# A change to a kernel

A Trainium2 kernel in Tile for eight cores. Each change is traced through the code before it is run; then its result is given, and at the end why.

## The inputs

From the reference program:

~~~python
D_MODEL = 1024
BATCH = 1
SEQ = 512
DEPTH = 1
PLE_DIM = 256
MOBA_HEADS = 8
MOBA_HEAD_DIM = D_MODEL // 16
MOBA_WIDTH = MOBA_HEADS * MOBA_HEAD_DIM
MOBA_BLOCK = 256
MOBA_TOPK = 3
MOBA_Q_CHUNK = 64
RET_HEADS = 4
RET_HEAD_DIM = D_MODEL // 8
RET_WIDTH = RET_HEADS * RET_HEAD_DIM
RET_CHUNK = 256
MIX_WIDTH = MOBA_WIDTH + RET_WIDTH
IN_PROJ_WIDTH = 3 * MOBA_WIDTH + 4 * RET_WIDTH
SEQ_PAD_MULTIPLE = 256
D_FF = 2816
CONV_WIDTH = 3
RMS_EPS = 1e-6
GN_EPS = 1e-5
kernel_name = "hymba_moba_retnet_convffn_ple"
_drawn_inputs = setup_float32
def setup_float32(seed: int = 0) -> dict:
    key = jax.random.key(0)
    ks = jax.random.split(key, 17)
    f32 = jnp.float32
    def nrm(k, shape, scale):
        return jax.random.normal(k, shape, f32) * scale
    def gain(k, shape):
        return 1.0 + 0.02 * jax.random.normal(k, shape, f32)
    return {
        "x": nrm(ks[0], (BATCH, SEQ, D_MODEL), 1.0),
        "p": nrm(ks[1], (DEPTH, BATCH, SEQ, PLE_DIM), 1.0),
        "attn_norm": gain(ks[2], (DEPTH, D_MODEL)),
        "w_in": nrm(ks[3], (DEPTH, D_MODEL, IN_PROJ_WIDTH), D_MODEL ** -0.5),
        "ret_norm": gain(ks[4], (DEPTH, RET_WIDTH)),
        "w_out": nrm(ks[5], (DEPTH, MIX_WIDTH, D_MODEL), MIX_WIDTH ** -0.5),
        "ffn_norm": gain(ks[6], (DEPTH, D_MODEL)),
        "w_up": nrm(ks[7], (DEPTH, D_MODEL, D_FF), D_MODEL ** -0.5),
        "w_gate": nrm(ks[8], (DEPTH, D_MODEL, D_FF), D_MODEL ** -0.5),
        "conv_w": nrm(ks[9], (DEPTH, CONV_WIDTH, D_FF), CONV_WIDTH ** -0.5),
        "conv_b": nrm(ks[10], (DEPTH, D_FF), 0.01),
        "w_down": nrm(ks[11], (DEPTH, D_FF, D_MODEL), D_FF ** -0.5),
        "ple_norm": gain(ks[12], (DEPTH, D_MODEL)),
        "w_ple": nrm(ks[13], (DEPTH, PLE_DIM, D_MODEL), PLE_DIM ** -0.5),
        "w_ple_gate": nrm(ks[14], (DEPTH, D_MODEL, D_MODEL), D_MODEL ** -0.5),
        "final_norm": gain(ks[15], (D_MODEL,)),
    }
def setup_float32(seed=0):
    import zlib
    import numpy as np
    out = dict(_drawn_inputs(seed))
    spreads = {}
    factors = {'attn_norm': 3.098,
     'ret_norm': 7.192,
     'ffn_norm': 10.718,
     'conv_b': 31.787,
     'ple_norm': 200.0,
     'final_norm': 23.374,
     'p': 6.569,
     'w_ple': 6.536,
     'w_ple_gate': 8.0}
    for name, (base, spread) in spreads.items():
        noise = np.random.default_rng([zlib.crc32(name.encode()), seed]).standard_normal(out[name].shape)
        drawn = base * np.exp(spread * noise) if base else spread * noise
        out[name] = __import__('jax').numpy.asarray(drawn.astype(out[name].dtype))
    for name, factor in factors.items():
        out[name] = (out[name] * factor).astype(out[name].dtype)
    return out
def setup_inputs():
    return {k: jnp.asarray(v).astype(jnp.bfloat16) for k, v in setup_float32(0).items()}
~~~

## The kernel

This version passes the check below.

~~~python
import math
import numpy as np
from concourse import mybir, bass
ALL = ("core_a", "core_b", "hbm")
F32, F16, BF = mybir.dt.float32, mybir.dt.float16, mybir.dt.bfloat16
I32 = mybir.dt.int32
ACT = mybir.ActivationFunctionType
ALU = mybir.AluOpType
AX = mybir.AxisListType
ENG = mybir.EngineType
S, D, NC = 512, 1024, 8
NH = 2
T = S // NH
RC = T // NC
NR = NH * RC
FF = 2816 // NC
MT = ((0, 128), (128, 128), (256, 96))
GROUP = [list(range(8))]
def input_shard_spec():
    return {
        "w_up": (None, None, ALL),
        "w_gate": (None, None, ALL),
        "w_down": (None, ALL, None),
        "conv_w": (None, None, ALL),
        "conv_b": (None, ALL),
    }
def kernel(tc, ins, outs):
    nc = tc.nc
    V, A, G, PE, SP = nc.vector, nc.scalar, nc.gpsimd, nc.tensor, nc.sync
    out = outs[0]
    x = ins["x"][0]
    w_in = ins["w_in"][0]
    head = np.zeros((8, 128, 2), np.float32)
    for c in range(8):
        head[c, :, 0] = 2.0 ** -(c + 1)
        head[c, :, 1] = math.log1p(-(2.0 ** (-5 - c // 2)))
    head_d = nc.inline_tensor(head, name="head_consts")
    stack = []
    def enter(cm):
        stack.append(cm)
        return cm.__enter__()
    sb = enter(tc.tile_pool(name="sb", bufs=1))
    wk = enter(tc.tile_pool(name="wk", bufs=2))
    pq = enter(tc.tile_pool(name="pq", bufs=8, space=bass.MemoryType.PSUM))
    def psum(shape, dt=F32):
        return pq.tile(shape, dt, name="p")
    pid = SP.partition_id()
    enter(tc.manual_schedule(engines={ENG.PE, ENG.Activation, ENG.DVE, ENG.SP}))
    A.preload_act_table_set("natural_log_exp_and_others")
    xx2 = [sb.tile([128, 2, D], BF, name=f"x{i}", tag=f"big{i}") for i in range(2)]
    xt = [xx2[i // 2][:, i % 2, :] for i in range(4)]
    for i in range(4):
        SP.dma_start(out=xt[i], in_=x[128 * i:128 * i + 128, :])
    vec = sb.tile([32, 128], BF, name="vec")
    for j, n in enumerate(("attn_norm", "ffn_norm", "ple_norm", "final_norm")):
        src = ins[n][0] if n != "final_norm" else ins[n]
        A.dma_start(out=vec[8 * j:8 * j + 8, :], in_=src.rearrange("(k p) -> k p", p=128))
    headc = sb.tile([128, 2], F32, name="headc")
    SP.dma_start(out=headc[:], in_=head_d[bass.ds(pid, 1), :, :].rearrange("a p c -> (a p) c"))
    def wcols(dst, off, n):
        return SP.dma_start(out=dst, in_=w_in[:, bass.ds(off, n)].rearrange("(k p) c -> p k c", p=128))
    pair = (pid // 2) * 128
    own = pid * 64
    oth = (pid // 2) * 256 + 64 - pid * 64
    wmqk = sb.tile([128, 8, 128], BF, name="wmqk")
    wrqk = sb.tile([128, 8, 256], BF, name="wrqk")
    wv = sb.tile([128, 8, 192], BF, name="wv")
    wgt = sb.tile([128, 8, 64], BF, name="wgt")
    wcols(wmqk[:, :, 0:64], own, 64)
    wcols(wmqk[:, :, 64:128], own + 512, 64)
    wcols(wrqk[:, :, 0:128], pair + 1536, 128)
    wcols(wrqk[:, :, 128:256], pair + 2048, 128)
    wcols(wv[:, :, 0:64], own + 1024, 64)
    wcols(wv[:, :, 64:128], own + 2560, 64)
    wcols(wv[:, :, 128:192], oth + 2560, 64)
    wcols(wgt[:], own + 3072, 64)
    gret = sb.tile([128, 1], BF, name="gret")
    SP.dma_start(out=gret[64:128, :], in_=ins["ret_norm"][0, bass.ds(own, 64)].rearrange("(p o) -> p o", o=1))
    xo = sb.tile([NR, D], BF, name="xo")
    for h in range(NH):
        SP.dma_start(out=xo[RC * h:RC * h + RC, :], in_=x[bass.ds(pid * RC + T * h, RC), :])
    wo = sb.tile([128, 8, D], BF, name="wo")
    for q in range(2):
        for p0 in (0, 64):
            SP.dma_start(out=wo[p0:p0 + 64, 4 * q:4 * q + 4, :],
                         in_=ins["w_out"][0, 8 * p0 + 256 * q:8 * p0 + 256 * q + 256, :].rearrange("(r p) n -> p r n", p=64))
    cvr = sb.tile([4, FF], BF, name="cvr")
    SP.dma_start(out=cvr[0:3, :], in_=ins["conv_w"][0])
    SP.dma_start(out=cvr[3:4, :], in_=ins["conv_b"][:, :])
    wu = sb.tile([128, 8, FF], BF, name="wu")
    wg = sb.tile([128, 8, FF], BF, name="wg")
    late = []
    for q in range(2):
        late.append(SP.dma_start(out=wu[:, 4 * q:4 * q + 4, :],
                    in_=ins["w_up"][0, 512 * q:512 * q + 512, :].rearrange("(k p) c -> p k c", p=128)))
    for q in range(2):
        SP.dma_start(out=wg[:, 4 * q:4 * q + 4, :],
                     in_=ins["w_gate"][0, 512 * q:512 * q + 512, :].rearrange("(k p) c -> p k c", p=128))
    wd = sb.tile([128, 3, D], BF, name="wd")
    SP.dma_start(out=wd[:, 0:2, :], in_=ins["w_down"][0, 0:256, :].rearrange("(k p) n -> p k n", p=128))
    SP.dma_start(out=wd[0:96, 2, :], in_=ins["w_down"][0, 256:352, :])
    po = sb.tile([NR, 256], BF, name="po")
    for h in range(NH):
        SP.dma_start(out=po[RC * h:RC * h + RC, :], in_=ins["p"][0, 0, bass.ds(pid * RC + T * h, RC), :])
    wp = sb.tile([128, 2, D], BF, name="wp")
    SP.dma_start(out=wp[:], in_=ins["w_ple"][0].rearrange("(k p) n -> p k n", p=128))
    wpg = sb.tile([128, 8, D], BF, name="wpg")
    for q in range(4):
        SP.dma_start(out=wpg[:, 2 * q:2 * q + 2, :],
                     in_=ins["w_ple_gate"][0, 256 * q:256 * q + 256, :].rearrange("(k p) n -> p k n", p=128))
    ones16 = sb.tile([128, 128], F16, name="ones16")
    V.memset(ones16[:], 1.0)
    id16 = sb.tile([128, 128], F16, name="id16")
    G.affine_select(id16[:], ones16[:], [[-1, 128]], ALU.is_equal, 0.0, base=0, channel_multiplier=1)
    idb = sb.tile([128, 128], BF, name="idb")
    V.tensor_copy(idb[:], id16[:])
    onesb = sb.tile([128, 128], BF, name="onesb")
    V.memset(onesb[:], 1.0)
    cst = sb.tile([128, 3], F32, name="cst")
    V.memset(cst[:, 0:1], 1e-6)
    V.memset(cst[:, 1:2], 1e-5)
    V.memset(cst[:, 2:3], -0.5 * math.log(128.0))
    eps6, eps5, lns = cst[:, 0:1], cst[:, 1:2], cst[:, 2:3]
    diff = sb.tile([128, 512], F32, name="diff", tag="big2")
    G.iota(diff[:], [[1, 512]], base=0, channel_multiplier=-1, allow_small_or_imprecise_dtypes=True)
    gps = psum([128, 32], BF)
    PE.transpose(gps[:], vec[:], idb[0:32, 0:32])
    gT = sb.tile([128, 32], F32, name="gT")
    V.tensor_copy(gT[:], gps[:])
    def gbc(j, n=RC):
        return gT[:, 8 * j:8 * j + 8].unsqueeze(2).to_broadcast([128, 8, n])
    decay = sb.tile([128, 512], F32, name="decay")
    alibi = sb.tile([128, 512], F16, name="alibi")
    def tables_act():
        dect = sb.tile([128, 512], F32, name="dect", tag="big3")
        A.activation(dect[:], diff[:], ACT.Exp, scale=headc[:, 1:2], bias=lns)
        G.affine_select(decay[:], dect[:], [[1, 512]], ALU.is_ge, 0.0, base=0, channel_multiplier=-1)
    def tables_dve():
        alt = sb.tile([128, 512], F16, name="alt")
        V.tensor_scalar(alt[:], diff[:], -384.0, headc[:, 0:1], ALU.add, ALU.mult)
        G.affine_select(alibi[:], alt[:], [[-1, 512]], ALU.is_ge, -60000.0, base=384, channel_multiplier=1)
    cw = sb.tile([128, 3, 4], F32, name="cw")
    def conv_consts():
        cps = psum([128, 3, 4], BF)
        for m, (c0, cn) in enumerate(MT):
            PE.transpose(cps[0:cn, m, :], cvr[:, c0:c0 + cn], idb[0:4, 0:4])
        V.tensor_copy(cw[:, 0:2, :], cps[:, 0:2, :])
        V.tensor_copy(cw[0:96, 2, :], cps[0:96, 2, :])
    hT = sb.tile([128, 8, S], F16, name="hT")
    rs1 = sb.tile([128, 4], F32, name="rs1")
    ss1 = sb.tile([128, 4], F32, name="ss1")
    def norm_sq(i, eng):
        junk = wk.tile([128, D], BF, name="junk")
        if eng is A:
            A.activation(junk[:], xt[i], ACT.Square, scale=1.0 / 32, accum_out=ss1[:, i:i + 1])
        else:
            V.scalar_tensor_tensor(junk[:], xt[i], 1.0 / D, xt[i], ALU.mult, ALU.mult,
                                   accum_out=ss1[:, i:i + 1])
    def norm_rs(i):
        A.activation(rs1[:, i:i + 1], ss1[:, i:i + 1], ACT.Ln, bias=eps6)
        A.activation(rs1[:, i:i + 1], rs1[:, i:i + 1], ACT.Exp, scale=-0.5)
    def norm_t(i, act_half=False):
        dg = wk.tile([128, 128], F16, name="dg")
        V.tensor_scalar(dg[:], id16[:], rs1[:, i:i + 1], None, ALU.mult)
        for kk in range(2):
            ps = psum([128, 4, 128])
            for k in range(4):
                kc = 4 * kk + k
                PE.matmul(ps[:, k, :], xt[i][:, 128 * kc:128 * kc + 128], dg[:], start=True, stop=True)
            if kk == 0 or not act_half:
                V.tensor_tensor(hT[:, 4 * kk:4 * kk + 4, 128 * i:128 * i + 128], ps[:],
                                gT[:, 4 * kk:4 * kk + 4].unsqueeze(2).to_broadcast([128, 4, 128]), ALU.mult)
            else:
                for k in range(4):
                    A.activation(hT[:, 4 + k, 128 * i:128 * i + 128], ps[:, k, :], ACT.Copy,
                                 scale=gT[:, 4 + k:5 + k])
    xoT = sb.tile([128, 8, NR], F32, name="xoT")
    peT = sb.tile([128, 8, NR], F32, name="peT")
    def own_rows():
        ps = psum([128, 8, NR], BF)
        for k in range(8):
            PE.transpose(ps[:, k, :], xo[:, 128 * k:128 * k + 128], idb[0:NR, 0:NR])
        A.activation(xoT[:], ps[:], ACT.Copy)
    def ple_part():
        ps = psum([128, 2, NR], BF)
        for k in range(2):
            PE.transpose(ps[:, k, :], po[:, 128 * k:128 * k + 128], idb[0:NR, 0:NR])
        pT = sb.tile([128, 2, NR], BF, name="pT")
        V.tensor_copy(pT[:], ps[:])
        ps2 = psum([128, 8, NR])
        for m in range(8):
            for k in range(2):
                PE.matmul(ps2[:, m, :], wp[:, k, 128 * m:128 * m + 128], pT[:, k, :], start=(k == 0), stop=(k == 1))
        A.activation(peT[:], ps2[:], ACT.Copy, scale=0.5)
    qT = sb.tile([64, S], F16, name="qT")
    kT = sb.tile([64, S], F16, name="kT")
    rqT = sb.tile([128, S], F16, name="rqT")
    rkT = sb.tile([128, S], F16, name="rkT")
    sgT = sb.tile([128, S], F32, name="sgT")
    vv = [sb.tile([128, 192], F16, name=f"vv{i}") for i in range(4)]
    def hs(h):
        return slice(T * h, T * h + T)
    def proj_qk(h):
        ps = psum([128, T])
        for k in range(8):
            PE.matmul(ps[:], wmqk[:, k, :], hT[:, k, hs(h)], start=(k == 0), stop=(k == 7))
        A.activation(qT[:, hs(h)], ps[0:64, :], ACT.Copy, scale=0.125)
        V.tensor_copy(kT[:, hs(h)], ps[64:128, :])
    def proj_r(h):
        for j, dst in ((0, rqT), (1, rkT)):
            ps = psum([128, T])
            for k in range(8):
                PE.matmul(ps[:], wrqk[:, k, 128 * j:128 * j + 128], hT[:, k, hs(h)], start=(k == 0), stop=(k == 7))
            if j == 0:
                A.activation(dst[:, hs(h)], ps[:], ACT.Copy)
            else:
                V.tensor_copy(dst[:, hs(h)], ps[:])
    def proj_v(i):
        ps = psum([128, 192])
        for k in range(8):
            PE.matmul(ps[:], hT[:, k, 128 * i:128 * i + 128], wv[:, k, :], start=(k == 0), stop=(k == 7))
        A.activation(vv[i][:], ps[:], ACT.Copy)
    def proj_g(h):
        ps = psum([128, T])
        for k in range(8):
            PE.matmul(ps[64:128, :], wgt[:, k, :], hT[:, k, hs(h)], start=(k == 0), stop=(k == 7))
        e = wk.tile([128, T], F32, name="sge")
        A.activation(e[64:128, :], ps[64:128, :], ACT.Exp, scale=-1.0)
        A.activation(e[64:128, :], e[64:128, :], ACT.Ln, bias=1.0)
        A.activation(e[64:128, :], e[64:128, :], ACT.Exp, scale=-1.0)
        V.scalar_tensor_tensor(sgT[64:128, hs(h)], ps[64:128, :], gretf[64:128, :], e[64:128, :], ALU.mult, ALU.mult)
    mixT = [sb.tile([128, 8, RC], F16, name=f"mixT{h}") for h in range(NH)]
    def mixcols(h, p0, ii, n=128):
        return mixT[h][p0:p0 + 64].rearrange("p s r -> p (s r)")[:, 128 * ii:128 * ii + n]
    prs, dgl, ptp = {}, {}, {}
    def moba_s(i):
        n = 128 * (i + 1)
        sc = psum([128, 512])
        PE.matmul(sc[:, 0:n], id16[:], alibi[:, 384 - 128 * i:512], start=True, stop=False)
        PE.matmul(sc[:, 0:n], qT[:, 128 * i:128 * i + 128], kT[:, 0:n], start=False, stop=True)
        nm = wk.tile([128, 1], F32, name="nm")
        V.tensor_reduce(nm[:], sc[:, 0:n], AX.X, ALU.max, negate=True)
        pr = sb.tile([128, n], F16, name=f"pr{i}")
        l = wk.tile([128, 1], F32, name="l")
        A.activation(pr[:], sc[:, 0:n], ACT.Exp, bias=nm[:], accum_out=l[:])
        rl = wk.tile([128, 1], F32, name="rl")
        V.reciprocal(rl[:], l[:])
        dg = sb.tile([128, 128], F16, name=f"dgl{i}")
        V.tensor_scalar(dg[:], id16[:], rl[:], None, ALU.mult)
        prs[i], dgl[i] = pr, dg
    def moba_t(i, eng):
        n = 128 * (i + 1)
        pt = psum([128, 512])
        for j in range(i + 1):
            PE.matmul(pt[:, 128 * j:128 * j + 128], prs[i][:, 128 * j:128 * j + 128], dgl[i][:], start=True, stop=True)
        pts = sb.tile([128, n], F16, name=f"pts{i}")
        if eng is A:
            A.activation(pts[:], pt[:, 0:n], ACT.Copy)
        else:
            V.tensor_copy(pts[:], pt[:, 0:n])
        ptp[i] = pts
    def moba_o(h):
        o = psum([64, T])
        for ii in range(2):
            i = 2 * h + ii
            for j in range(i + 1):
                PE.matmul(o[:, 128 * ii:128 * ii + 128], vv[j][:, 0:64], ptp[i][:, 128 * j:128 * j + 128],
                          start=(j == 0), stop=(j == i))
        A.activation(mixcols(h, 0, 0, T), o[:], ACT.Copy)
    stt = {}
    def ret_s(h):
        for j in range(2 * (h + 1)):
            q0 = max(T * h, 128 * j)
            w = T * h + T - q0
            ps = psum([128, T])
            PE.matmul(ps[:, 0:w], rkT[:, 128 * j:128 * j + 128], rqT[:, q0:q0 + w], start=True, stop=True)
            st = sb.tile([128, w], F16, name=f"st{h}{j}")
            stt[h, j] = (st, q0)
            V.tensor_tensor(st[:], ps[:, 0:w], decay[:, q0 - 128 * j:q0 - 128 * j + w], ALU.mult)
    ons = {}
    def ret_o(h):
        o = psum([128, 2, 128])
        for ii in range(2):
            i = 2 * h + ii
            for j in range(i + 1):
                st, q0 = stt[h, j]
                c = 128 * i - q0
                PE.matmul(o[:, ii, :], st[:, c:c + 128], vv[j][:, 64:192], start=(j == 0), stop=(j == i))
        ba = wk.tile([128, 2, 2], F32, name="ba")
        for ii in range(2):
            bs = wk.tile([128, 6], F32, name="bs")
            V.bn_stats(bs[:], o[:, ii, :])
            V.bn_aggr(ba[:, ii, :], bs[:])
        rs = wk.tile([128, 2], F32, name="grs")
        A.activation(rs[:], ba[:, :, 1], ACT.Ln, bias=eps5)
        A.activation(rs[:], rs[:], ACT.Exp, scale=-0.5)
        on = sb.tile([128, 2, 64], F16, name=f"on{h}")
        for ii in range(2):
            V.tensor_scalar(on[:, ii, :], o[:, ii, 0:64], ba[:, ii, 0:1], rs[:, ii:ii + 1], ALU.subtract, ALU.mult)
        ons[h] = on
    def ret_t(h):
        tp = psum([128, T], F16)
        for ii in range(2):
            PE.transpose(tp[64:128, 128 * ii:128 * ii + 128], ons[h][:, ii, :], id16[:])
        V.tensor_tensor(mixcols(h, 64, 0, T), tp[64:128, :], sgT[64:128, hs(h)], ALU.mult)
    def rsqrt_act(ps):
        y = wk.tile([128, RC], F32, name="ya")
        A.activation(y[:], ps, ACT.Ln, scale=1.0 / D, bias=eps6)
        A.activation(y[:], y[:], ACT.Exp, scale=-0.5)
        return y
    def rsqrt_dve(ps, eps, mul=1.0):
        xx = wk.tile([128, RC], F32, name="nx")
        V.tensor_scalar(xx[:], ps, 1.0 / D, eps, ALU.mult, ALU.add)
        sh = wk.tile([128, RC], I32, name="nsh")
        V.tensor_scalar(sh[:], xx[:].bitcast(I32), 1, None, ALU.logical_shift_right)
        y = wk.tile([128, RC], F32, name="ny")
        V.tensor_scalar(y[:].bitcast(I32), sh[:], -1.0, float(0x5F3759DF), ALU.mult, ALU.add)
        a = wk.tile([128, RC], F32, name="na")
        for _ in range(2):
            V.tensor_tensor(a[:], y[:], y[:], ALU.mult)
            V.scalar_tensor_tensor(a[:], a[:], -0.5, xx[:], ALU.mult, ALU.mult)
            V.scalar_tensor_tensor(y[:], a[:], 1.5, y[:], ALU.add, ALU.mult)
        return y
    def bc(t):
        return t[:].unsqueeze(1).to_broadcast([128, 8, RC])
    def sumsq(src):
        sq = wk.tile([128, 8, RC], BF, name="sq")
        A.activation(sq[:], src, ACT.Square)
        ps = psum([128, RC])
        for m in range(8):
            PE.matmul(ps[:], onesb[:], sq[:, m, :], start=(m == 0), stop=(m == 7))
        return ps
    def gather(dst, src, stream, **kw):
        with tc.collective(replica_groups=GROUP, shared_outs=[dst], sems=1, stream=stream) as cc:
            inc = cc.remote_dma_broadcast_einops(dst, src, remote_sem=cc.sems[0], **kw)
            cc.wait_inc(cc.sems[0], inc, acquire=[dst])
    x2T, hA, mixR = {}, {}, {}
    def attn_send(h):
        mixR[h] = sb.tile([128, 8, RC], F16, name=f"mixR{h}")
        gather(mixR[h][:], mixT[h][:], f"m{h}", rearrange="R P S F -> S P R F")
    def attn_out(h):
        ps = psum([128, 8, RC])
        for m in range(8):
            for r in range(8):
                PE.matmul(ps[:, m, :], wo[:, r, 128 * m:128 * m + 128], mixR[h][:, r, :], start=(r == 0), stop=(r == 7))
        x2T[h] = sb.tile([128, 8, RC], F32, name=f"x2T{h}")
        V.tensor_tensor(x2T[h][:], ps[:], xoT[:, :, RC * h:RC * h + RC], ALU.add)
        ss = sumsq(x2T[h][:])
        xg = wk.tile([128, 8, RC], F32, name="xg")
        V.tensor_tensor(xg[:], x2T[h][:], gbc(1), ALU.mult)
        rs = rsqrt_act(ss[:])
        h2 = sb.tile([128, 8, RC], F16, name=f"h2{h}")
        V.tensor_tensor(h2[:], xg[:], bc(rs), ALU.mult)
        hA[h] = sb.tile([128, 8, 8 * RC], F16, name=f"hA{h}")
        gather(hA[h][:], h2[:].rearrange("p m r -> p (m r)"), f"g{h}", repeat="R P F -> S P R F")
    upc, act, fps = {}, {}, {}
    part = {}
    def ffn_mm(h, m):
        c0, cn = MT[m]
        rhs = hA[h][:].rearrange("p r (m c) -> p m r c", m=8)
        ps = psum([128, 2, T])
        fps[h, m] = ps
        for j, w in enumerate((wu, wg)):
            for k in range(8):
                PE.matmul(ps[0:cn, j, :], w[:, k, c0:c0 + cn], rhs[:, k], start=(k == 0), stop=(k == 7))
    def ffn_act(h, m):
        c0, cn = MT[m]
        ps = fps[h, m]
        u = sb.tile([128, T + 2], F32, name=f"u{h}{m}")
        upc[h, m] = u
        if h == 0:
            G.memset(u[0:cn, 0:2], 0.0)
        else:
            G.tensor_copy(u[0:cn, 0:2], upc[h - 1, m][0:cn, T:T + 2])
        A.activation(u[0:cn, 2:T + 2], ps[0:cn, 0, :], ACT.Copy)
        c = wk.tile([128, T], F32, name="cv")
        V.tensor_scalar(c[0:cn], u[0:cn, 2:T + 2], cw[0:cn, m, 2:3], cw[0:cn, m, 3:4], ALU.mult, ALU.add)
        V.scalar_tensor_tensor(c[0:cn], u[0:cn, 1:T + 1], cw[0:cn, m, 1:2], c[0:cn], ALU.mult, ALU.add)
        V.scalar_tensor_tensor(c[0:cn], u[0:cn, 0:T], cw[0:cn, m, 0:1], c[0:cn], ALU.mult, ALU.add)
        ge = wk.tile([128, T], F32, name="ge")
        A.activation(ge[0:cn], c[0:cn], ACT.Gelu_apprx_tanh)
        a = sb.tile([128, T], BF, name=f"act{h}{m}")
        act[h, m] = a
        V.tensor_tensor(a[0:cn], ge[0:cn], ps[0:cn, 1, :], ALU.mult)
    def down(h, mp):
        if mp == 0:
            part[h] = sb.tile([128, 8, 8, RC], BF, name=f"part{h}", tag=f"big{h}")
        ps = psum([128, 2, T])
        for j in range(2):
            m = 2 * mp + j
            for k, (c0, cn) in enumerate(MT):
                PE.matmul(ps[:, j, :], wd[0:cn, k, 128 * m:128 * m + 128], act[h, k][0:cn], start=(k == 0), stop=(k == 2))
        for j in range(2):
            m = 2 * mp + j
            dst = part[h][:, :, m, :]
            src = ps[:, j, :].rearrange("p (s r) -> p s r", s=8)
            if j == 0:
                A.activation(dst, src, ACT.Copy)
            else:
                V.tensor_copy(dst, src)
    ts = {}
    def tail_send(h):
        rcv = sb.tile([128, 8, 8 * RC], BF, name=f"rcv{h}")
        ts["rcv", h] = rcv
        gather(rcv[:], part[h][:].rearrange("p s m r -> p s (m r)"), f"r{h}", rearrange="R P S F -> S P R F")
    def tail_acc(h):
        rcv = ts["rcv", h]
        ps = psum([128, 8 * RC])
        for r in range(8):
            PE.matmul(ps[:], idb[:], rcv[:, r, :], start=(r == 0), stop=(r == 7))
        x3 = sb.tile([128, 8, RC], F32, name=f"x3{h}")
        V.tensor_tensor(x3[:], ps[:].rearrange("p (m r) -> p m r", m=8), x2T[h][:], ALU.add)
        x3h = sb.tile([128, 8, RC], F16, name=f"x3h{h}")
        V.scalar_tensor_tensor(x3h[:], x3[:], 1.0 / 16, gbc(2), ALU.mult, ALU.mult)
        ts["x3", h], ts["x3h", h] = x3, x3h
    def tail_z(h):
        x3, x3h = ts["x3", h], ts["x3h", h]
        ss = sumsq(x3[:])
        z = psum([128, 8, RC])
        for m in range(8):
            for k in range(8):
                PE.matmul(z[:, m, :], wpg[:, k, 128 * m:128 * m + 128], x3h[:, k, :], start=(k == 0), stop=(k == 7))
        rs = rsqrt_dve(ss[:], 1e-6)
        zs = sb.tile([128, 8, RC], F32, name=f"zs{h}")
        V.tensor_tensor(zs[:], z[:], bc(rs), ALU.mult)
        A.activation(zs[:], zs[:], ACT.Tanh, scale=8.0)
        x4 = zs
        V.scalar_tensor_tensor(x4[:], zs[:], 1.0, peT[:, :, RC * h:RC * h + RC], ALU.add, ALU.mult)
        V.tensor_tensor(x4[:], x4[:], x3[:], ALU.add)
        ts["x4", h] = x4
    def tail_y(h):
        x4 = ts["x4", h]
        sq = wk.tile([128, 8, RC], BF, name="sq")
        A.activation(sq[:], x4[:], ACT.Square)
        ss = psum([RC, 1])
        for m in range(8):
            PE.matmul(ss[:], sq[:, m, :], onesb[:, 0:1], start=(m == 0), stop=(m == 7))
        xg = wk.tile([128, 8, RC], BF, name="xgy")
        V.tensor_tensor(xg[:], x4[:], gbc(3), ALU.mult)
        tp = psum([RC, 8, 128], BF)
        for m in range(8):
            PE.transpose(tp[:, m, :], xg[:, m, :], idb[:])
        rs = rsqrt_rows(ss[:])
        y = sb.tile([RC, D], BF, name=f"y{h}", tag=f"big{2 + h}")
        V.tensor_scalar(y[:, 0:512], tp[:, 0:4, :].rearrange("p m c -> p (m c)"), rs[:], None, ALU.mult)
        A.activation(y[:, 512:1024], tp[:, 4:8, :].rearrange("p m c -> p (m c)"), ACT.Copy, scale=rs[:])
        yall = sb.tile([RC, 8, D], BF, name=f"yall{h}")
        gather(yall[:], y[:], f"y{h}", repeat="R P F -> S P R F")
        SP.dma_start(out=out[0, T * h:T * h + T, :].rearrange("(s r) n -> r s n", s=8), in_=yall[:])
    def rsqrt_rows(ps):
        t = wk.tile([RC, 4], F32, name="nr")
        xx, y, a = t[:, 0:1], t[:, 1:2], t[:, 2:3]
        sh = wk.tile([RC, 1], I32, name="nrs")
        V.tensor_scalar(xx, ps, 1.0 / D, 1e-6, ALU.mult, ALU.add)
        V.tensor_scalar(sh[:], xx.bitcast(I32), 1, None, ALU.logical_shift_right)
        V.tensor_scalar(y.bitcast(I32), sh[:], -1.0, float(0x5F3759DF), ALU.mult, ALU.add)
        for _ in range(2):
            V.tensor_tensor(a, y, y, ALU.mult)
            V.scalar_tensor_tensor(a, a, -0.5, xx, ALU.mult, ALU.mult)
            V.scalar_tensor_tensor(y, a, 1.5, y, ALU.add, ALU.mult)
        r = wk.tile([RC, 1], F32, name="nrr")
        V.tensor_copy(r[:], y)
        return r
    norm_sq(0, A)
    norm_sq(1, V)
    norm_rs(0)
    norm_rs(1)
    norm_sq(2, A)
    norm_rs(2)
    norm_sq(3, A)
    norm_rs(3)
    norm_t(0)
    norm_t(1)
    tables_act()
    tables_dve()
    proj_qk(0)
    norm_t(2)
    norm_t(3, act_half=True)
    proj_qk(1)
    gretf = sb.tile([128, 1], F32, name="gretf")
    for i in range(4):
        moba_s(i)
    moba_t(0, V)
    moba_t(1, V)
    proj_r(0)
    moba_t(2, A)
    proj_r(1)
    moba_t(3, A)
    ret_s(0)
    V.tensor_copy(gretf[64:128, :], gret[64:128, :])
    proj_v(0)
    proj_v(1)
    ret_s(1)
    ret_o(0)
    moba_o(0)
    proj_g(0)
    ret_t(0)
    attn_send(0)
    proj_v(2)
    proj_v(3)
    ret_o(1)
    moba_o(1)
    proj_g(1)
    ret_t(1)
    attn_send(1)
    own_rows()
    conv_consts()
    attn_out(0)
    attn_out(1)
    A.preload_act_table_set("gelu_apprx_tanh_and_others")
    for m in range(3):
        ffn_mm(0, m)
        ffn_act(0, m)
    ple_part()
    for mp in range(4):
        down(0, mp)
    tail_send(0)
    for m in range(3):
        ffn_mm(1, m)
        ffn_act(1, m)
    tail_acc(0)
    tail_z(0)
    for mp in range(4):
        down(1, mp)
    tail_send(1)
    tail_y(0)
    tail_acc(1)
    tail_z(1)
    tail_y(1)
    for cm in reversed(stack):
        cm.__exit__(None, None, None)
~~~

## The check

Each version is built for the chip and then run in the instruction-level simulator with its race detector on. The run must end, and the outputs must be finite and agree with the reference within bounds. A version can fail by a data race, a semaphore race, a deadlock, NaN or inf, wrong values, a read of memory that it has not written, or a refusal by the build. The simulator fills memory that was never written with NaN and refuses most reads of bytes that still belong to an earlier tile. Tile gives a tile its slot at its first write; tiles of one tag take their slots in the order in which the code first writes them, while other ready work may be reordered; a deadlock over slots is found when the kernel is built.

## Change 1, to the kernel above

~~~diff
--- before.py
+++ after.py
@@ -18,6 +18,7 @@
 GROUP = [list(range(8))]
 def input_shard_spec():
     return {
+        "w_out": (None, None, ALL),
         "w_up": (None, None, ALL),
         "w_gate": (None, None, ALL),
         "w_down": (None, ALL, None),
@@ -76,37 +77,42 @@
     wcols(wgt[:], own + 3072, 64)
     gret = sb.tile([128, 1], BF, name="gret")
     SP.dma_start(out=gret[64:128, :], in_=ins["ret_norm"][0, bass.ds(own, 64)].rearrange("(p o) -> p o", o=1))
-    xo = sb.tile([NR, D], BF, name="xo")
-    for h in range(NH):
-        SP.dma_start(out=xo[RC * h:RC * h + RC, :], in_=x[bass.ds(pid * RC + T * h, RC), :])
-    wo = sb.tile([128, 8, D], BF, name="wo")
-    for q in range(2):
-        for p0 in (0, 64):
-            SP.dma_start(out=wo[p0:p0 + 64, 4 * q:4 * q + 4, :],
-                         in_=ins["w_out"][0, 8 * p0 + 256 * q:8 * p0 + 256 * q + 256, :].rearrange("(r p) n -> p r n", p=64))
+    fno = sb.tile([128, 1], BF, name="fno")
+    SP.dma_start(out=fno[:], in_=ins["ffn_norm"][0, bass.ds(pid * 128, 128)].rearrange("(p o) -> p o", o=1))
+    wo = sb.tile([128, 8, 128], BF, name="wo")
+    for p0 in (0, 64):
+        SP.dma_start(out=wo[p0:p0 + 64], in_=ins["w_out"][0, 8 * p0:8 * p0 + 512, :].rearrange("(r p) n -> p r n", p=64))
+    xr = sb.tile([128, 4, 128], BF, name="xr")
+    SP.dma_start(out=xr[:], in_=x[:, bass.ds(pid * 128, 128)].rearrange("(i p) c -> p i c", p=128))
     cvr = sb.tile([4, FF], BF, name="cvr")
     SP.dma_start(out=cvr[0:3, :], in_=ins["conv_w"][0])
     SP.dma_start(out=cvr[3:4, :], in_=ins["conv_b"][:, :])
     wu = sb.tile([128, 8, FF], BF, name="wu")
     wg = sb.tile([128, 8, FF], BF, name="wg")
-    late = []
     for q in range(2):
-        late.append(SP.dma_start(out=wu[:, 4 * q:4 * q + 4, :],
-                    in_=ins["w_up"][0, 512 * q:512 * q + 512, :].rearrange("(k p) c -> p k c", p=128)))
-    for q in range(2):
-        SP.dma_start(out=wg[:, 4 * q:4 * q + 4, :],
+        SP.dma_start(out=wu[:, 4 * q:4 * q + 4, :],
+                     in_=ins["w_up"][0, 512 * q:512 * q + 512, :].rearrange("(k p) c -> p k c", p=128))
+    def sp_after(anchor, **kw):
+        d = SP.dma_start(**kw)
+        tc.add_manual_dep(d.ins, anchor.ins.name,
+                          mybir.DependencyInfo(mybir.DependencyClass.Sync, mybir.DependencyReason.DATA),
+                          reason="load order")
+    def load_wg(anchor):
+        for q in range(2):
+            sp_after(anchor, out=wg[:, 4 * q:4 * q + 4, :],
                      in_=ins["w_gate"][0, 512 * q:512 * q + 512, :].rearrange("(k p) c -> p k c", p=128))
     wd = sb.tile([128, 3, D], BF, name="wd")
-    SP.dma_start(out=wd[:, 0:2, :], in_=ins["w_down"][0, 0:256, :].rearrange("(k p) n -> p k n", p=128))
-    SP.dma_start(out=wd[0:96, 2, :], in_=ins["w_down"][0, 256:352, :])
     po = sb.tile([NR, 256], BF, name="po")
-    for h in range(NH):
-        SP.dma_start(out=po[RC * h:RC * h + RC, :], in_=ins["p"][0, 0, bass.ds(pid * RC + T * h, RC), :])
     wp = sb.tile([128, 2, D], BF, name="wp")
-    SP.dma_start(out=wp[:], in_=ins["w_ple"][0].rearrange("(k p) n -> p k n", p=128))
     wpg = sb.tile([128, 8, D], BF, name="wpg")
-    for q in range(4):
-        SP.dma_start(out=wpg[:, 2 * q:2 * q + 2, :],
+    def load_rest(anchor):
+        sp_after(anchor, out=wd[:, 0:2, :], in_=ins["w_down"][0, 0:256, :].rearrange("(k p) n -> p k n", p=128))
+        sp_after(anchor, out=wd[0:96, 2, :], in_=ins["w_down"][0, 256:352, :])
+        for h in range(NH):
+            sp_after(anchor, out=po[RC * h:RC * h + RC, :], in_=ins["p"][0, 0, bass.ds(pid * RC + T * h, RC), :])
+        sp_after(anchor, out=wp[:], in_=ins["w_ple"][0].rearrange("(k p) n -> p k n", p=128))
+        for q in range(4):
+            sp_after(anchor, out=wpg[:, 2 * q:2 * q + 2, :],
                      in_=ins["w_ple_gate"][0, 256 * q:256 * q + 256, :].rearrange("(k p) n -> p k n", p=128))
     ones16 = sb.tile([128, 128], F16, name="ones16")
     V.memset(ones16[:], 1.0)
@@ -116,17 +122,29 @@
     V.tensor_copy(idb[:], id16[:])
     onesb = sb.tile([128, 128], BF, name="onesb")
     V.memset(onesb[:], 1.0)
-    cst = sb.tile([128, 3], F32, name="cst")
+    cst = sb.tile([128, 5], F32, name="cst")
     V.memset(cst[:, 0:1], 1e-6)
     V.memset(cst[:, 1:2], 1e-5)
     V.memset(cst[:, 2:3], -0.5 * math.log(128.0))
+    V.memset(cst[:, 3:5], -0.5)
     eps6, eps5, lns = cst[:, 0:1], cst[:, 1:2], cst[:, 2:3]
     diff = sb.tile([128, 512], F32, name="diff", tag="big2")
     G.iota(diff[:], [[1, 512]], base=0, channel_multiplier=-1, allow_small_or_imprecise_dtypes=True)
-    gps = psum([128, 32], BF)
-    PE.transpose(gps[:], vec[:], idb[0:32, 0:32])
+    ones32 = sb.tile([128, 128], F32, name="ones32")
+    V.memset(ones32[:], 1.0)
+    id32 = sb.tile([128, 128], F32, name="id32")
+    V.tensor_copy(id32[:], id16[:])
+    wrm = sb.tile([128, 512], BF, name="wrm")
+    G.memset(wrm[:], 0.0)
+    def warm(n, cols=512):
+        ps = psum([128, 512])
+        for _ in range(n):
+            PE.matmul(ps[:, 0:cols], wrm[:, 0:128], wrm[:, 0:cols], start=True, stop=True)
     gT = sb.tile([128, 32], F32, name="gT")
-    V.tensor_copy(gT[:], gps[:])
+    def load_gains():
+        gps = psum([128, 32], BF)
+        PE.transpose(gps[:], vec[:], idb[0:32, 0:32])
+        V.tensor_copy(gT[:], gps[:])
     def gbc(j, n=RC):
         return gT[:, 8 * j:8 * j + 8].unsqueeze(2).to_broadcast([128, 8, n])
     decay = sb.tile([128, 512], F32, name="decay")
@@ -159,7 +177,8 @@
     def norm_rs(i):
         A.activation(rs1[:, i:i + 1], ss1[:, i:i + 1], ACT.Ln, bias=eps6)
         A.activation(rs1[:, i:i + 1], rs1[:, i:i + 1], ACT.Exp, scale=-0.5)
-    def norm_t(i, act_half=False):
+    nps = {}
+    def norm_mm(i):
         dg = wk.tile([128, 128], F16, name="dg")
         V.tensor_scalar(dg[:], id16[:], rs1[:, i:i + 1], None, ALU.mult)
         for kk in range(2):
@@ -167,20 +186,24 @@
             for k in range(4):
                 kc = 4 * kk + k
                 PE.matmul(ps[:, k, :], xt[i][:, 128 * kc:128 * kc + 128], dg[:], start=True, stop=True)
-            if kk == 0 or not act_half:
-                V.tensor_tensor(hT[:, 4 * kk:4 * kk + 4, 128 * i:128 * i + 128], ps[:],
-                                gT[:, 4 * kk:4 * kk + 4].unsqueeze(2).to_broadcast([128, 4, 128]), ALU.mult)
-            else:
-                for k in range(4):
-                    A.activation(hT[:, 4 + k, 128 * i:128 * i + 128], ps[:, k, :], ACT.Copy,
-                                 scale=gT[:, 4 + k:5 + k])
-    xoT = sb.tile([128, 8, NR], F32, name="xoT")
+            nps[i, kk] = ps
+    def norm_ev(i, kk, eng):
+        ps = nps[i, kk]
+        if eng is V:
+            V.tensor_tensor(hT[:, 4 * kk:4 * kk + 4, 128 * i:128 * i + 128], ps[:],
+                            gT[:, 4 * kk:4 * kk + 4].unsqueeze(2).to_broadcast([128, 4, 128]), ALU.mult)
+        else:
+            for k in range(4 * kk, 4 * kk + 4):
+                A.activation(hT[:, k, 128 * i:128 * i + 128], ps[:, k - 4 * kk, :], ACT.Copy, scale=gT[:, k:k + 1])
+    xrT = sb.tile([128, S], F32, name="xrT")
     peT = sb.tile([128, 8, NR], F32, name="peT")
-    def own_rows():
-        ps = psum([128, 8, NR], BF)
-        for k in range(8):
-            PE.transpose(ps[:, k, :], xo[:, 128 * k:128 * k + 128], idb[0:NR, 0:NR])
-        A.activation(xoT[:], ps[:], ACT.Copy)
+    fnf = sb.tile([128, 1], F32, name="fnf")
+    def own_cols():
+        ps = psum([128, 4, 128], BF)
+        for i in range(4):
+            PE.transpose(ps[:, i, :], xr[:, i, :], idb[:])
+        A.activation(xrT[:], ps[:].rearrange("p i c -> p (i c)"), ACT.Copy)
+        V.tensor_copy(fnf[:], fno[:])
     def ple_part():
         ps = psum([128, 2, NR], BF)
         for k in range(2):
@@ -200,21 +223,26 @@
     vv = [sb.tile([128, 192], F16, name=f"vv{i}") for i in range(4)]
     def hs(h):
         return slice(T * h, T * h + T)
-    def proj_qk(h):
+    pqk, pr_, = {}, {}
+    def qk_mm(h):
         ps = psum([128, T])
         for k in range(8):
             PE.matmul(ps[:], wmqk[:, k, :], hT[:, k, hs(h)], start=(k == 0), stop=(k == 7))
-        A.activation(qT[:, hs(h)], ps[0:64, :], ACT.Copy, scale=0.125)
-        V.tensor_copy(kT[:, hs(h)], ps[64:128, :])
-    def proj_r(h):
-        for j, dst in ((0, rqT), (1, rkT)):
-            ps = psum([128, T])
-            for k in range(8):
-                PE.matmul(ps[:], wrqk[:, k, 128 * j:128 * j + 128], hT[:, k, hs(h)], start=(k == 0), stop=(k == 7))
-            if j == 0:
-                A.activation(dst[:, hs(h)], ps[:], ACT.Copy)
-            else:
-                V.tensor_copy(dst[:, hs(h)], ps[:])
+        pqk[h] = ps
+    def qk_ev(h):
+        A.activation(qT[:, hs(h)], pqk[h][0:64, :], ACT.Copy, scale=0.125)
+        V.tensor_copy(kT[:, hs(h)], pqk[h][64:128, :])
+    def r_mm(h, j):
+        ps = psum([128, T])
+        for k in range(8):
+            PE.matmul(ps[:], wrqk[:, k, 128 * j:128 * j + 128], hT[:, k, hs(h)], start=(k == 0), stop=(k == 7))
+        pr_[h, j] = ps
+    def r_ev(h, j, eng):
+        dst = (rqT, rkT)[j]
+        if eng is A:
+            A.activation(dst[:, hs(h)], pr_[h, j][:], ACT.Copy)
+        else:
+            V.tensor_copy(dst[:, hs(h)], pr_[h, j][:])
     def proj_v(i):
         ps = psum([128, 192])
         for k in range(8):
@@ -233,21 +261,28 @@
     def mixcols(h, p0, ii, n=128):
         return mixT[h][p0:p0 + 64].rearrange("p s r -> p (s r)")[:, 128 * ii:128 * ii + n]
     prs, dgl, ptp = {}, {}, {}
-    def moba_s(i):
+    scs, lls = {}, {}
+    def sc_mm(i):
         n = 128 * (i + 1)
         sc = psum([128, 512])
         PE.matmul(sc[:, 0:n], id16[:], alibi[:, 384 - 128 * i:512], start=True, stop=False)
         PE.matmul(sc[:, 0:n], qT[:, 128 * i:128 * i + 128], kT[:, 0:n], start=False, stop=True)
-        nm = wk.tile([128, 1], F32, name="nm")
+        scs[i] = sc
+    def sc_exp(i):
+        n = 128 * (i + 1)
+        sc = scs[i]
+        nm = sb.tile([128, 1], F32, name=f"nm{i}")
         V.tensor_reduce(nm[:], sc[:, 0:n], AX.X, ALU.max, negate=True)
         pr = sb.tile([128, n], F16, name=f"pr{i}")
-        l = wk.tile([128, 1], F32, name="l")
+        l = sb.tile([128, 1], F32, name=f"l{i}")
         A.activation(pr[:], sc[:, 0:n], ACT.Exp, bias=nm[:], accum_out=l[:])
-        rl = wk.tile([128, 1], F32, name="rl")
-        V.reciprocal(rl[:], l[:])
+        prs[i], lls[i] = pr, l
+    def sc_dg(i):
+        rl = sb.tile([128, 1], F32, name=f"rl{i}")
+        V.reciprocal(rl[:], lls[i][:])
         dg = sb.tile([128, 128], F16, name=f"dgl{i}")
-        V.tensor_scalar(dg[:], id16[:], rl[:], None, ALU.mult)
-        prs[i], dgl[i] = pr, dg
+        G.tensor_scalar(dg[:], id16[:], rl[:], None, ALU.mult)
+        dgl[i] = dg
     def moba_t(i, eng):
         n = 128 * (i + 1)
         pt = psum([128, 512])
@@ -278,6 +313,7 @@
             stt[h, j] = (st, q0)
             V.tensor_tensor(st[:], ps[:, 0:w], decay[:, q0 - 128 * j:q0 - 128 * j + w], ALU.mult)
     ons = {}
+    ops = {}
     def ret_o(h):
         o = psum([128, 2, 128])
         for ii in range(2):
@@ -286,11 +322,15 @@
                 st, q0 = stt[h, j]
                 c = 128 * i - q0
                 PE.matmul(o[:, ii, :], st[:, c:c + 128], vv[j][:, 64:192], start=(j == 0), stop=(j == i))
+        ops[h] = o
+    def ret_gn(h):
+        o = ops[h]
         ba = wk.tile([128, 2, 2], F32, name="ba")
+        bs = wk.tile([128, 2, 6], F32, name="bs")
         for ii in range(2):
-            bs = wk.tile([128, 6], F32, name="bs")
-            V.bn_stats(bs[:], o[:, ii, :])
-            V.bn_aggr(ba[:, ii, :], bs[:])
+            V.bn_stats(bs[:, ii, :], o[:, ii, :])
+        for ii in range(2):
+            V.bn_aggr(ba[:, ii, :], bs[:, ii, :])
         rs = wk.tile([128, 2], F32, name="grs")
         A.activation(rs[:], ba[:, :, 1], ACT.Ln, bias=eps5)
         A.activation(rs[:], rs[:], ACT.Exp, scale=-0.5)
@@ -303,11 +343,6 @@
         for ii in range(2):
             PE.transpose(tp[64:128, 128 * ii:128 * ii + 128], ons[h][:, ii, :], id16[:])
         V.tensor_tensor(mixcols(h, 64, 0, T), tp[64:128, :], sgT[64:128, hs(h)], ALU.mult)
-    def rsqrt_act(ps):
-        y = wk.tile([128, RC], F32, name="ya")
-        A.activation(y[:], ps, ACT.Ln, scale=1.0 / D, bias=eps6)
-        A.activation(y[:], y[:], ACT.Exp, scale=-0.5)
-        return y
     def rsqrt_dve(ps, eps, mul=1.0):
         xx = wk.tile([128, RC], F32, name="nx")
         V.tensor_scalar(xx[:], ps, 1.0 / D, eps, ALU.mult, ALU.add)
@@ -334,57 +369,74 @@
         with tc.collective(replica_groups=GROUP, shared_outs=[dst], sems=1, stream=stream) as cc:
             inc = cc.remote_dma_broadcast_einops(dst, src, remote_sem=cc.sems[0], **kw)
             cc.wait_inc(cc.sems[0], inc, acquire=[dst])
-    x2T, hA, mixR = {}, {}, {}
+    hA, mixR = {}, {}
+    x2o, pay, part, rsb = {}, {}, {}, {}
+    HP = T + 4
     def attn_send(h):
-        mixR[h] = sb.tile([128, 8, RC], F16, name=f"mixR{h}")
-        gather(mixR[h][:], mixT[h][:], f"m{h}", rearrange="R P S F -> S P R F")
+        mixR[h] = sb.tile([128, 8, T], F16, name=f"mixR{h}")
+        gather(mixR[h][:], mixT[h][:].rearrange("p s r -> p (s r)"), f"m{h}", repeat="R P F -> S P R F")
     def attn_out(h):
-        ps = psum([128, 8, RC])
-        for m in range(8):
-            for r in range(8):
-                PE.matmul(ps[:, m, :], wo[:, r, 128 * m:128 * m + 128], mixR[h][:, r, :], start=(r == 0), stop=(r == 7))
-        x2T[h] = sb.tile([128, 8, RC], F32, name=f"x2T{h}")
-        V.tensor_tensor(x2T[h][:], ps[:], xoT[:, :, RC * h:RC * h + RC], ALU.add)
-        ss = sumsq(x2T[h][:])
-        xg = wk.tile([128, 8, RC], F32, name="xg")
-        V.tensor_tensor(xg[:], x2T[h][:], gbc(1), ALU.mult)
-        rs = rsqrt_act(ss[:])
-        h2 = sb.tile([128, 8, RC], F16, name=f"h2{h}")
-        V.tensor_tensor(h2[:], xg[:], bc(rs), ALU.mult)
-        hA[h] = sb.tile([128, 8, 8 * RC], F16, name=f"hA{h}")
-        gather(hA[h][:], h2[:].rearrange("p m r -> p (m r)"), f"g{h}", repeat="R P F -> S P R F")
-    upc, act, fps = {}, {}, {}
-    part = {}
+        ps = psum([128, T])
+        for r in range(8):
+            mm = PE.matmul(ps[:], wo[:, r, :], mixR[h][:, r, :], start=(r == 0), stop=(r == 7))
+            if r == 0:
+                first = mm
+        x2 = sb.tile([128, T], F32, name=f"x2o{h}")
+        V.tensor_tensor(x2[:], ps[:], xrT[:, hs(h)], ALU.add)
+        sq = wk.tile([128, T], BF, name="sqo")
+        A.activation(sq[:], x2[:], ACT.Square)
+        p = sb.tile([128, HP], F16, name=f"pay{h}")
+        V.tensor_scalar(p[:, 0:T], x2[:], fnf[:], None, ALU.mult)
+        ss = psum([128, 2])
+        for t in range(2):
+            PE.matmul(ss[:, t:t + 1], sq[:, 128 * t:128 * t + 128], onesb[:, 0:1], start=True, stop=True)
+        V.tensor_copy(p[:, T:HP].bitcast(F32), ss[:])
+        hA[h] = sb.tile([128, 8, HP], F16, name=f"hA{h}")
+        gather(hA[h][:], p[:], f"g{h}", repeat="R P F -> S P R F")
+        part[h] = sb.tile([128, 8, 9, RC], BF, name=f"part{h}", tag=f"big{h}")
+        A.activation(part[h][:, :, 8, :].bitcast(F16), x2[:].rearrange("p (s r) -> p s r", s=8), ACT.Copy)
+        return first
+    def rows_rs(h):
+        s2 = wk.tile([128, 2], F32, name="s2")
+        V.tensor_reduce(s2[:], hA[h][:, :, T:HP].bitcast(F32).rearrange("p r t -> p t r"), AX.X, ALU.add)
+        G.tensor_scalar(s2[:], s2[:], 1.0 / D, 1e-6, ALU.mult, ALU.add)
+        r2 = wk.tile([128, 2], F32, name="r2")
+        G.tensor_tensor(r2[:], s2[:], cst[:, 3:5], ALU.pow)
+        dg = wk.tile([128, 2, 128], F32, name="dgr")
+        for t in range(2):
+            V.tensor_scalar(dg[:, t, :], id32[:], r2[:, t:t + 1], None, ALU.mult)
+        ps = psum([128, T])
+        PE.matmul(ps[:], ones32[:], dg[:].rearrange("p t c -> p (t c)"), start=True, stop=True)
+        rsb[h] = sb.tile([128, T], F32, name=f"rsb{h}")
+        A.activation(rsb[h][:], ps[:], ACT.Copy)
+    act, fps = {}, {}
+    up = [sb.tile([128, S + 2], F32, name=f"u{m}") for m in range(3)]
+    for m in range(3):
+        G.memset(up[m][:, 0:2], 0.0)
     def ffn_mm(h, m):
         c0, cn = MT[m]
-        rhs = hA[h][:].rearrange("p r (m c) -> p m r c", m=8)
         ps = psum([128, 2, T])
         fps[h, m] = ps
         for j, w in enumerate((wu, wg)):
             for k in range(8):
-                PE.matmul(ps[0:cn, j, :], w[:, k, c0:c0 + cn], rhs[:, k], start=(k == 0), stop=(k == 7))
+                mm = PE.matmul(ps[0:cn, j, :], w[:, k, c0:c0 + cn], hA[h][:, k, 0:T], start=(k == 0), stop=(k == 7))
+        return mm
     def ffn_act(h, m):
         c0, cn = MT[m]
-        ps = fps[h, m]
-        u = sb.tile([128, T + 2], F32, name=f"u{h}{m}")
-        upc[h, m] = u
-        if h == 0:
-            G.memset(u[0:cn, 0:2], 0.0)
-        else:
-            G.tensor_copy(u[0:cn, 0:2], upc[h - 1, m][0:cn, T:T + 2])
-        A.activation(u[0:cn, 2:T + 2], ps[0:cn, 0, :], ACT.Copy)
+        ps, u, t = fps[h, m], up[m], T * h
+        V.tensor_tensor(u[0:cn, t + 2:t + T + 2], ps[0:cn, 0, :], rsb[h][0:cn], ALU.mult)
         c = wk.tile([128, T], F32, name="cv")
-        V.tensor_scalar(c[0:cn], u[0:cn, 2:T + 2], cw[0:cn, m, 2:3], cw[0:cn, m, 3:4], ALU.mult, ALU.add)
-        V.scalar_tensor_tensor(c[0:cn], u[0:cn, 1:T + 1], cw[0:cn, m, 1:2], c[0:cn], ALU.mult, ALU.add)
-        V.scalar_tensor_tensor(c[0:cn], u[0:cn, 0:T], cw[0:cn, m, 0:1], c[0:cn], ALU.mult, ALU.add)
+        A.activation(c[0:cn], u[0:cn, t + 2:t + T + 2], ACT.Identity, scale=cw[0:cn, m, 2:3], bias=cw[0:cn, m, 3:4])
+        gs = wk.tile([128, T], F32, name="gs")
+        V.tensor_tensor(gs[0:cn], ps[0:cn, 1, :], rsb[h][0:cn], ALU.mult)
+        V.scalar_tensor_tensor(c[0:cn], u[0:cn, t + 1:t + T + 1], cw[0:cn, m, 1:2], c[0:cn], ALU.mult, ALU.add)
+        V.scalar_tensor_tensor(c[0:cn], u[0:cn, t:t + T], cw[0:cn, m, 0:1], c[0:cn], ALU.mult, ALU.add)
         ge = wk.tile([128, T], F32, name="ge")
         A.activation(ge[0:cn], c[0:cn], ACT.Gelu_apprx_tanh)
         a = sb.tile([128, T], BF, name=f"act{h}{m}")
         act[h, m] = a
-        V.tensor_tensor(a[0:cn], ge[0:cn], ps[0:cn, 1, :], ALU.mult)
+        V.tensor_tensor(a[0:cn], ge[0:cn], gs[0:cn], ALU.mult)
     def down(h, mp):
-        if mp == 0:
-            part[h] = sb.tile([128, 8, 8, RC], BF, name=f"part{h}", tag=f"big{h}")
         ps = psum([128, 2, T])
         for j in range(2):
             m = 2 * mp + j
@@ -400,16 +452,17 @@
                 V.tensor_copy(dst, src)
     ts = {}
     def tail_send(h):
-        rcv = sb.tile([128, 8, 8 * RC], BF, name=f"rcv{h}")
+        rcv = sb.tile([128, 8, 9 * RC], BF, name=f"rcv{h}")
         ts["rcv", h] = rcv
         gather(rcv[:], part[h][:].rearrange("p s m r -> p s (m r)"), f"r{h}", rearrange="R P S F -> S P R F")
     def tail_acc(h):
         rcv = ts["rcv", h]
         ps = psum([128, 8 * RC])
         for r in range(8):
-            PE.matmul(ps[:], idb[:], rcv[:, r, :], start=(r == 0), stop=(r == 7))
+            PE.matmul(ps[:], idb[:], rcv[:, r, 0:8 * RC], start=(r == 0), stop=(r == 7))
         x3 = sb.tile([128, 8, RC], F32, name=f"x3{h}")
-        V.tensor_tensor(x3[:], ps[:].rearrange("p (m r) -> p m r", m=8), x2T[h][:], ALU.add)
+        V.tensor_tensor(x3[:], ps[:].rearrange("p (m r) -> p m r", m=8),
+                        rcv[:, :, 8 * RC:].bitcast(F16), ALU.add)
         x3h = sb.tile([128, 8, RC], F16, name=f"x3h{h}")
         V.scalar_tensor_tensor(x3h[:], x3[:], 1.0 / 16, gbc(2), ALU.mult, ALU.mult)
         ts["x3", h], ts["x3h", h] = x3, x3h
@@ -440,15 +493,20 @@
         tp = psum([RC, 8, 128], BF)
         for m in range(8):
             PE.transpose(tp[:, m, :], xg[:, m, :], idb[:])
-        rs = rsqrt_rows(ss[:])
+        rs = rsqrt_rows(ss[:], h)
         y = sb.tile([RC, D], BF, name=f"y{h}", tag=f"big{2 + h}")
         V.tensor_scalar(y[:, 0:512], tp[:, 0:4, :].rearrange("p m c -> p (m c)"), rs[:], None, ALU.mult)
         A.activation(y[:, 512:1024], tp[:, 4:8, :].rearrange("p m c -> p (m c)"), ACT.Copy, scale=rs[:])
         yall = sb.tile([RC, 8, D], BF, name=f"yall{h}")
         gather(yall[:], y[:], f"y{h}", repeat="R P F -> S P R F")
         SP.dma_start(out=out[0, T * h:T * h + T, :].rearrange("(s r) n -> r s n", s=8), in_=yall[:])
-    def rsqrt_rows(ps):
+    def rsqrt_rows(ps, h):
         t = wk.tile([RC, 4], F32, name="nr")
+        if h == 1:
+            V.tensor_scalar(t[:, 0:1], ps, 1.0 / D, 1e-6, ALU.mult, ALU.add)
+            r = wk.tile([RC, 1], F32, name="nrr")
+            G.tensor_tensor(r[:], t[:, 0:1], cst[0:RC, 3:4], ALU.pow)
+            return r
         xx, y, a = t[:, 0:1], t[:, 1:2], t[:, 2:3]
         sh = wk.tile([RC, 1], I32, name="nrs")
         V.tensor_scalar(xx, ps, 1.0 / D, 1e-6, ALU.mult, ALU.add)
@@ -461,63 +519,98 @@
         r = wk.tile([RC, 1], F32, name="nrr")
         V.tensor_copy(r[:], y)
         return r
+    warm(10)
     norm_sq(0, A)
     norm_sq(1, V)
     norm_rs(0)
     norm_rs(1)
     norm_sq(2, A)
+    load_gains()
+    norm_mm(0)
+    norm_ev(0, 0, V)
+    norm_ev(0, 1, V)
     norm_rs(2)
+    norm_mm(1)
     norm_sq(3, A)
     norm_rs(3)
-    norm_t(0)
-    norm_t(1)
+    norm_ev(1, 0, V)
+    norm_ev(1, 1, V)
+    norm_mm(2)
+    qk_mm(0)
+    norm_ev(2, 0, V)
+    norm_ev(2, 1, A)
+    norm_mm(3)
+    norm_ev(3, 0, V)
+    norm_ev(3, 1, A)
+    qk_ev(0)
+    tables_dve()
     tables_act()
-    tables_dve()
-    proj_qk(0)
-    norm_t(2)
-    norm_t(3, act_half=True)
-    proj_qk(1)
-    gretf = sb.tile([128, 1], F32, name="gretf")
-    for i in range(4):
-        moba_s(i)
+    sc_mm(0)
+    sc_mm(1)
+    qk_mm(1)
+    sc_exp(0)
+    sc_exp(1)
+    qk_ev(1)
+    r_mm(0, 0)
+    r_mm(0, 1)
+    sc_mm(2)
+    sc_mm(3)
+    sc_dg(0)
+    sc_dg(1)
+    r_ev(0, 0, A)
+    r_ev(0, 1, V)
+    sc_exp(2)
+    sc_exp(3)
+    ret_s(0)
     moba_t(0, V)
     moba_t(1, V)
-    proj_r(0)
-    moba_t(2, A)
-    proj_r(1)
-    moba_t(3, A)
-    ret_s(0)
-    V.tensor_copy(gretf[64:128, :], gret[64:128, :])
     proj_v(0)
     proj_v(1)
-    ret_s(1)
     ret_o(0)
     moba_o(0)
+    gretf = sb.tile([128, 1], F32, name="gretf")
+    V.tensor_copy(gretf[64:128, :], gret[64:128, :])
+    ret_gn(0)
     proj_g(0)
+    r_mm(1, 0)
     ret_t(0)
     attn_send(0)
+    r_mm(1, 1)
+    r_ev(1, 0, A)
+    r_ev(1, 1, V)
+    sc_dg(2)
+    sc_dg(3)
     proj_v(2)
     proj_v(3)
+    moba_t(2, A)
+    moba_t(3, A)
+    ret_s(1)
+    proj_g(1)
     ret_o(1)
     moba_o(1)
-    proj_g(1)
+    ret_gn(1)
     ret_t(1)
     attn_send(1)
-    own_rows()
+    own_cols()
     conv_consts()
-    attn_out(0)
+    load_wg(attn_out(0))
     attn_out(1)
     A.preload_act_table_set("gelu_apprx_tanh_and_others")
     for m in range(3):
         ffn_mm(0, m)
+        if m == 0:
+            rows_rs(0)
         ffn_act(0, m)
-    ple_part()
+    load_rest(ffn_mm(1, 0))
+    rows_rs(1)
+    ffn_act(1, 0)
     for mp in range(4):
         down(0, mp)
     tail_send(0)
-    for m in range(3):
+    for m in (1, 2):
         ffn_mm(1, m)
         ffn_act(1, m)
+    ple_part()
     tail_acc(0)
     tail_z(0)
     for mp in range(4):
~~~

### Trace

1. The diff in order.
- Inputs: `w_out` is sharded by column, so `wo` is [128, 8, 128]; `xo` gives way to `xr` [128, 4, 128] and `fno` [128, 1].
- Loads: `wg`, `wd`, `po`, `wp`, `wpg` move into `load_wg` and `load_rest`, with a manual Sync edge to a matmul.
- Constants: `cst` has five columns; `ones32`, `id32`, `wrm` and a warm-up are new; the gain transpose moves into `load_gains`.
- Front: norm, projection, score and group-norm helpers split into matmul and evacuation; `dgl` moves to G.
- Attention output: `mixR` is [128, 8, 256]; each core makes 128 columns for all tokens. `hA` is [128, 8, 260], with sums of squares in four F16 columns.
- FFN: `rows_rs` builds `rsb`; `up[m]` spans both halves; `part` and `rcv` gain a ninth block carrying x2.
- Tail: `rsqrt_rows` uses G pow for h=1; the call order changes.

2. `w_out` rows. For p0=0 rows 0..511 become r=0..7, p=0..63; for p0=64 the slice `8 * p0:8 * p0 + 512` is 512..1023. `mixT` holds MoBA in partitions 0..63 and retention in 64..127, so `wo[:, r, :]` meets `mixR[h][:, r, :]` from core r. Flattening `"p s r -> p (s r)"` gives token 32s+r, the order `xrT[:, hs(h)]` also has. Columns line up only if the shard on a core is number pid, because `x` and `ffn_norm` are cut at `pid * 128`. The printed lines do not show the shard numbering. Earlier the FF shards needed only to agree with one another, so this is a new reliance; nothing printed contradicts it.

3. `xr` to `xrT`. Each `PE.transpose(ps[:, i, :], xr[:, i, :], idb[:])` is BF to BF, 128 elements, 1024 bytes in all, inside one bank. The order (i c) is the token. `fnf` is written in `own_cols()`, called before `attn_out(0)`. Both reads have their writer.

4. Payload. `p[:, T:HP].bitcast(F32)` starts at byte 512 and is two words; an `hA` row is 520 bytes, a multiple of 4, so all eight slots stay aligned. The two `ss` matmuls have K=128 columns and M=128 tokens, writing columns 0 and 1. Does the second `start=True` harm the first? The Trainium skill states that it clears bits, not data, and nothing accumulates later. `ss[token, t]` is this core's share. After the gather, `"p r t -> p t r"` reduced over X sums eight shares into [128, 2] in F32. The gather carries F32 bits under an F16 dtype; some low halves will look like F16 NaN. Source and destination are both F16, so no cast is printed, and the only numeric reader bitcasts back to F32. Whether a DMA's bits are tested for NaN is not shown.

5. `rows_rs`. `s2/D + 1e-6` is positive, and `cst[:, 3:5]` is -0.5, written by `V.memset(cst[:, 3:5], -0.5)`. All G operands are SBUF, so the ban on GpSimd touching PSUM is respected. The diagonal has `dg[c, t, c] = r2[c, t]`; multiplying by `ones32` puts `r2[c, t]` in every row at column 128t+c, that is, by token. The output is 256 F32, 1024 bytes. The scale is constant over k, so applying it after the up and gate matmuls is algebraically right. `fnf` went in before the gather, per input channel, also right.

6. Convolution. `up[m][:, 0:2]` is zeroed. h=0 writes columns 2..257; h=1 writes 258..513. For h=1 the taps read 257..512 and 256..511, so columns 256 and 257 are tokens 254 and 255. h=0's `ffn_act(0, m)` precedes for every m. `ACT.Identity` computes scale·u + bias with pointer operands; identity is filler in every table set. `c` then gets taps 1 and 0 in place.

7. `part` slot. Size is 8·9·32·2 = 4608 bytes against 4096 for `xx2`, so tags `big0` and `big1` grow to 4608. The first write is now the block 8 copy in `attn_out(h)`. Last readers of `xx2` are `norm_mm(1)` and `norm_mm(3)`, long before. `down` fills m=0..7, so all nine blocks are written before `tail_send`. Destination s receives, from R, block 8 with column chunk R and tokens 32s..32s+31; `rcv[:, :, 8 * RC:].bitcast(F16)` is then [128, 8, 32], indexed as x3 is. The idb sum reads only `0:8 * RC`, so F16 bits never enter it as BF. That closes the suspicion of reinterpretation.

8. Late loads: can the edge loop? `wg` waits for the first matmul of `attn_out(0)`, which reads `wo`, not `wg`; its first reader `ffn_mm(0, 0)` is later. `wd`, `wp`, `po`, `wpg` wait for `ffn_mm(1, 0)`, which needs `wu`, `wg`, `hA[1]`; the hA[1] gather is written before. The first `wd` reader, `down(0, 0)`, follows on PE. No load is needed by its own anchor. The edge direction is read as the DMA depending on the anchor, which the label "load order" fits.

9. PSUM slots, eight of tag `p`. Live counts: after `norm_mm(2)` and `qk_mm(0)`, 3; with `norm_mm(3)`, c0 and c1 already have evacuations queued ahead, so 3 held; `sc_mm(0)`, `sc_mm(1)`, `qk_mm(1)`, 3; `r_mm(0,0)`, `r_mm(0,1)`, `sc_mm(2)`, `sc_mm(3)`, 4. Around `ret_o(0)` one is held to `ret_gn(0)`, while `moba_o(0)` drains. `r_mm(1,0)` is held across `ret_t(0)` and `r_mm(1,1)`: 2. In the FFN, `fps` plus the `rows_rs` tile is 2. No eighth unread tile ever stands in the way.

10. Order of names. `load_gains()` precedes `norm_ev(0, 0, V)`. `norm_rs(2)` and `norm_rs(3)` precede their `norm_mm`. `qk_ev(0)` and `tables_dve()` precede `sc_mm(0)`. `sc_mm(1)` needs only `kT[:, 0:256]`. `r_ev(1, *)` precedes `ret_s(1)`; `gretf` is copied before `proj_g(0)`; `ple_part()` precedes `tail_z(0)`. `wrm` is memset before `warm(10)` reads it, and the warm tile has no reader.

11. G and space. `G.tensor_scalar(dg[:], id16[:], rl[:], ...)` has SBUF operands only. If gather waits sit on G, `sc_dg(2)` waits for `mixR[0]`, which depends on no core's `dgl[2]`. Space: `wo` gives back 14336 bytes and other removals about 9 KiB; the additions are of similar size. Gather destinations have names of their own, so no slot is overwritten remotely while in earlier use.

12. Weighing: no certain fault was met. Residual risks are the shard numbering in step 2, the F32 bits moved as F16, and pow on G. The riskiest new access is the read of `rcv[:, :, 8 * RC:].bitcast(F16)`; it is closed by `A.activation(part[h][:, :, 8, :].bitcast(F16), ...)` before the send. The forecast is a pass.

Verdict before the run: it passes the check (chance of passing: 79 in 100).

### Result

The version produced NaN or inf.

~~~text
concourse.bass_interp.WorkerFailure: Worker process crashed during simulation: 1 (exit code 1), 3 (exit code 1), 4 (exit code 1), 5 (exit code 1), 7 (exit code 1), 8 (exit code 1)
Worker 1 raised bass_rust.NonfiniteError: pay0_623 has 8 nan elements, 0.02403846153846154%
(The other workers' errors are in this exception's `raised`, and on stderr.)
~~~

## Why change 1 failed

Another version passed the same check. Against the failing version:

~~~diff
--- before.py
+++ after.py
@@ -390,7 +390,9 @@
         ss = psum([128, 2])
         for t in range(2):
             PE.matmul(ss[:, t:t + 1], sq[:, 128 * t:128 * t + 128], onesb[:, 0:1], start=True, stop=True)
-        V.tensor_copy(p[:, T:HP].bitcast(F32), ss[:])
+        sv = p[:, T:HP].bitcast(BF)
+        V.tensor_copy(sv[:, 0:2], ss[:])
+        V.tensor_tensor(sv[:, 2:4], ss[:], sv[:, 0:2], ALU.subtract)
         hA[h] = sb.tile([128, 8, HP], F16, name=f"hA{h}")
         gather(hA[h][:], p[:], f"g{h}", repeat="R P F -> S P R F")
         part[h] = sb.tile([128, 8, 9, RC], BF, name=f"part{h}", tag=f"big{h}")
@@ -398,7 +400,7 @@
         return first
     def rows_rs(h):
         s2 = wk.tile([128, 2], F32, name="s2")
-        V.tensor_reduce(s2[:], hA[h][:, :, T:HP].bitcast(F32).rearrange("p r t -> p t r"), AX.X, ALU.add)
+        V.tensor_reduce(s2[:], hA[h][:, :, T:HP].bitcast(BF).rearrange("p r (k t) -> p t r k", k=2), AX.XY, ALU.add)
         G.tensor_scalar(s2[:], s2[:], 1.0 / D, 1e-6, ALU.mult, ALU.add)
         r2 = wk.tile([128, 2], F32, name="r2")
         G.tensor_tensor(r2[:], s2[:], cst[:, 3:5], ALU.pow)
~~~

`V.tensor_copy(p[:, T:HP].bitcast(F32), ss[:])` stores two F32 sums per partition in the last four columns of `p`, an F16 tile of 128 × 260 = 33280 elements. 8 / 33280 is 0.0240 percent, the printed figure, so `pay0` was tested as F16.

A half-word is an F16 NaN when its five exponent bits are all ones and its fraction is not zero. The upper half of an F32 sum of ordinary size (0x43xx for 128 to 256) is finite. The lower half holds arbitrary mantissa bits, so about one in 32 qualifies: 256 sums per core give about 8. The message names no instruction; likely the gather, which reads `p[:]` as F16, met them.

The repair stores a BF head and a BF remainder, `sv[:, 0:2]` and `sv[:, 2:4]`. Read as F16, a BF word is NaN or inf only for magnitudes near 2^121 and above, so these words are finite. `"p r (k t) -> p t r k"` with `AX.XY` adds both parts again. This removes the NaN patterns, at slightly lower precision.

The deciding rule, that bits are judged by the dtype under which they are read, here F16, fits the message. On a chip the gather moves F16 to F16 unchanged and the only numeric reader bitcasts back to F32, so only the checker objects.

The trace in hindsight. Step 4 reached the place and stopped: "some low halves will look like F16 NaN", then "Whether a DMA's bits are tested for NaN is not shown". It assumed that an equal dtype at both ends made the pattern harmless, though the check fails a version for NaN and the payload tile is declared F16.

The count was open before the run: 128 partitions times two sums is 256 low halves per half-sequence, and at one in 32 a core with none is very unlikely. Step 12 listed "the F32 bits moved as F16" as residual, though the presence of such patterns was close to certain on every schedule; only the checker's rule was open.

Step 12 also named the `rcv` bitcast as the riskiest access. Step 7 cleared it only through the range of the idb sum. The firmer reason is the bit pattern: an F16 word read as BF is NaN or inf only from 0x7F80 in magnitude, and there the F16 value is already NaN. The passing version keeps that block.

To carry over. When a payload packs one dtype's bits into a tile of another and is sent under the tile's dtype, work out which bit patterns are NaN or inf in the carrier and how many words can hold them. F32 low halves in F16 give about one in 32.
